# Two residual layers of blocked attention, gated recurrence and gated mixing

A Trainium2 kernel in Tile, and a series of changes to it. Each change is traced through the code, then its result is given.

For each of two layers the kernel walks three groups of three 128-token tiles; the second group holds the sample tile. Each group's projections are TensorE products of a high part and a low part, and generator lanes for attention (`lane_c`), the gated recurrence (`lane_b`) and the gated token mix (`lane_a`) advance one step per `tick`. Rows 2 and 3 of `mix` come from `lane_b` and rows 4 to 7 from `zc`, and an output product over all eight rows feeds the residual sum and the norm. PSUM is shared as two `mm` slots and six `ax` slots, and SBUF scratch is allocated by tag with a fixed slot count. The scheduler derives read and write dependencies from the traced code, while `acquire` and `release` add ordering edges for some rings.

## The inputs

The reference program's inputs, by name, type and shape:

~~~text
x_prompt: float32 [1, 1024, 1024]
x_sample: float32 [8, 16, 1024]
cache_k: float32 [2, 8, 128, 2, 64]
cache_v: float32 [2, 8, 128, 2, 64]
state_hgrn: float32 [2, 8, 4, 64, 64]
w_in: float32 [2, 1024, 3072]
ln_v_g: float32 [2, 256]
ln_v_b: float32 [2, 256]
w_s: float32 [2, 4, 128, 128]
b_s: float32 [2, 4, 128]
lb_param: float32 [2, 256]
norm_b_g: float32 [2, 64]
sinks: float32 [2, 8]
w_out: float32 [2, 1024, 1024]
ln_g: float32 [2, 1024]
ln_b: float32 [2, 1024]
~~~

## The kernel

This version passes the check below. Parts that the changes do not touch are left out, as marked.

~~~python
import numpy as np
from contextlib import ExitStack
import concourse.bass as bass
import concourse.tile as tile
from concourse import mybir
from concourse._compat import with_exitstack
F32 = mybir.dt.float32
F32R = mybir.dt.float32r
BF16 = mybir.dt.bfloat16
U32 = mybir.dt.uint32
AF = mybir.ActivationFunctionType
ALU = mybir.AluOpType
AX = mybir.AxisListType
PSUM = bass.MemoryType.PSUM
DRAM = bass.MemoryType.DRAM
DEPTH = 2
D = 1024
P = 128
CB = 256
ALPHA = float((2 * DEPTH) ** 0.25)
LN_EPS = 1e-5
RMS_EPS = 1e-6
TINY = float(2.0 ** -60)
NWST = 4
WDVE = ((1, 2), (1, 3), (1, 2, 3), (1,), (1,), (1, 3))
NB1 = 3
NC4 = 3
PPT = 1
NEA = 3
WDVE0 = (0, 1, 2, 3)
ACT_NORM = (3, 2, 4, 4, 1, 0)
POOL_OPS = ('mgzfy', 'mDrVyf', 'mgDrzVXQfw', 'mgzf', 'mgDrVyf', 'mgrVQfw')
NMM = 2
NAX = 6
WP = 4000
LPT = 3
AY = 5
AYL = 1
NWARM = 13
LNM = ('DAD', 'DAD', 'DAD', 'DAD', 'DPD', 'SSS')
LATT = 5
GROUPS = ((0, 1, 2), (3, 4, "s"), (5, 6, 7))
SG = 1
P0 = 'K Q0 Q1 -BX +C +X I F Q +B ZB U Z -C C0 C1 +N -X V +A'
PN = 'K Q0 Q1 -BX +C O0 O1 O2 O3 +X F Q U I +B ZB Z -C C0 C1 +N -X V +A'
PL = 'K Q0 Q1 -BX +C O0 O1 O2 O3 +X U F Q I +B ZB Z -X V +A -C C0 C1'
LEVELS = (32, 16, 8, 4)
_O = {}
# ... lines 49 to 54 left out
NCONST = _off
NTMP = 512
NPRM = 22
def _constants():
    c = np.zeros((128, NCONST), np.float32)
    def put(n, a):
        o, w = _O[n]
        c[:, o:o + w] = a
    j = np.arange(128)[:, None]
    m = j % 64
    i = np.arange(64)[None, :]
    put("idn", np.eye(128))
    put("mAp", i // 8 > m // 8)
# ... lines 68 to 71 left out
    pos = np.concatenate([512 + np.tile(np.arange(16), 8), np.arange(1024)]).astype(np.float32)
    ang = (pos[:, None] * inv[None, :]).astype(np.float32).astype(np.float64)
    cos, sin = np.cos(ang), np.sin(ang)
    lay = lambda a: a.reshape(9, 128, 16).transpose(1, 0, 2).reshape(128, 144)
    put("cos", lay(np.concatenate([cos, cos], 1)))
    put("sin", lay(np.concatenate([-sin, sin], 1)))
    put("bo", (16 * (j // 64) == np.arange(32)[None]))
    put("par", (j // 16 % 2 == np.arange(2)[None]))
    put("mh", -0.5)
    put("b8", (j // 16 == np.arange(8)[None]))
    t = np.arange(128)
    put("rmp", (t % 64 != 0)[None])
    put("rms", (t % 16 != 0)[None])
    return c
@with_exitstack
def body(ctx: ExitStack, tc: tile.TileContext, A, O, cst):
    nc = tc.nc
    act, dve, pool, pe = nc.scalar, nc.vector, nc.gpsimd, nc.tensor
    kp = ctx.enter_context(tc.tile_pool(name="kp", bufs=1))
    sp = ctx.enter_context(tc.tile_pool(name="sp", bufs=1))
    ps_mm = ctx.enter_context(tc.tile_pool(name="ps_mm", bufs=NMM, space=PSUM))
    ps_ax = ctx.enter_context(tc.tile_pool(name="ps_ax", bufs=NAX, space=PSUM))
    dp = ctx.enter_context(tc.tile_pool(name="dp", bufs=1, space=DRAM))
    uid = [0]
    def T(tag, shape, bufs, dt=F32):
        uid[0] += 1
        return sp.tile(shape, dt, tag=tag, bufs=bufs, name=f"{tag}_{uid[0]}")
    def K(name, shape, dt=F32):
        return kp.tile(shape, dt, tag=name, name=name)
    def MM(shape):
        uid[0] += 1
        return ps_mm.tile(shape, F32, tag="mm", name=f"mm_{uid[0]}")
    def AXT(shape):
        uid[0] += 1
        return ps_ax.tile(shape, F32, tag="ax", name=f"ax_{uid[0]}")
    def copy(o, i):
        return act.activation(o, i, AF.Copy)
    rings = {}
    def acquire(tag, bufs, *writers):
        r = rings.setdefault(tag, [0, []])
        r[0] += 1
        k = r[0] - 1 - bufs
        if k >= 0:
            for w in writers:
                tc.add_manual_dep(w.ins, r[1][k].ins.name, mybir.DependencyInfo(
                    mybir.DependencyClass.NoSync, mybir.DependencyReason.SCHED_ONLY), reason="ring order")
    def release(tag, ins, n=1):
        rings[tag][1] += [ins] * n
    def tt(e, o, a, b, op):
        return e.tensor_tensor(o, a, b, op=op)
    def split(hi, lo, src, lo_eng):
        copy(hi, src)
        tt(lo_eng, lo, src, hi.bitcast(F32), ALU.subtract)
    tmpc = T("t3k", [P, NTMP], 5)
    nc.sync.dma_start(tmpc[:, 0:P], cst[:, 0:P])
    ct = K("ct", [P, NCONST - NTMP])
    def C(n):
        o, w = _O[n]
        return ct[:, o - NTMP:o - NTMP + w]
    m4, b4 = C("m4").bitcast(U32), C("b4").bitcast(U32)
    idn, mab = K("idn", [P, P]), K("mab", [P, NTMP - P], BF16)
    copy(idn, tmpc[:, 0:P])
    bo, par, mh = C("bo"), C("par"), C("mh")
    W4 = K("W4", [P, 4, 2, P])
    pool.memset(W4, 0.0)
    cosT = C("cos").rearrange("p (t c) -> p t c", c=16)
    sinT = C("sin").rearrange("p (t c) -> p t c", c=16)
    mrow = K("mrow", [1, 320], BF16)
    dve.memset(mrow[:, 0:64], 1.0)
    dve.memset(mrow[:, 64:128], 0.0)
    dve.memset(mrow[:, 128:192], 1.0)
    dve.memset(mrow[:, 192:320], -1e30)
    m_lo, m_hi, m_neg = mrow[:, 0:128], mrow[:, 64:192], mrow[:, 192:320]
    prm, nsink = K("prm", [P, NPRM]), K("nsink", [P, 18])
    sinkP, nsinkP = (a[:, 0:16].rearrange("p (l h) -> p l h", l=2) for a in (prm, nsink))
    sinkS, nsinkS = prm[:, 16:18], nsink[:, 16:18]
    lbt = prm[:, 18:22].rearrange("p (q l) -> p q l", q=2)
    lbm, lbe = K("lbm", [P, 2]), K("lbe", [P, 2, DEPTH])
    lbd, lb, lbo = K("lbd", [P, 2]), K("lb", [P, 2]), K("lbo", [P, 2])
    def params():
        nc.sync.dma_start(tmpc[:, P:], cst[:, P:NTMP])
        nc.sync.dma_start(ct, cst[:, NTMP:])
        dve.tensor_copy(mab, tmpc[:, P:])
        nc.sync.dma_start(prm, A["prm"])
        dve.tensor_scalar(nsink, prm[:, 0:18], -1.0, None, ALU.mult)
        tt(dve, lbm, lbt[:, :, 0], lbt[:, :, 1], ALU.max)
        tt(dve, lbe, lbt, lbm.unsqueeze(2).to_broadcast([P, 2, DEPTH]), ALU.subtract)
        act.activation(lbe, lbe, AF.Exp)
        tt(dve, lbd, lbe[:, :, 0], lbe[:, :, 1], ALU.add)
        dve.reciprocal(lbd, lbd)
        tt(dve, lb, lbe[:, :, 1], lbd, ALU.mult)
        dve.tensor_scalar(lbo, lb, -1.0, 1.0, ALU.mult, ALU.add)
    x1 = dp.tile([9 * P, D], F32, tag="x1", name="x1")
    def xrows(l, t):
        if l > 0:
            i = 0 if t == "s" else t + 1
            return x1[i * P:(i + 1) * P, :]
        return A["x_sample"].rearrange("b t d -> (b t) d") if t == "s" else A["x_prompt"][0, t * P:(t + 1) * P, :]
    def load_xT(tiles, parts=1):
        r = []
        for t in tiles:
            xr = T("xrow", [P, D], 3)
            src, w = A["xT"][:, 0 if t == "s" else t + 1].rearrange("p k t -> p (k t)"), D // parts
            for i in range(parts):
                nc.sync.dma_start(xr[:, i * w:(i + 1) * w], src[:, i * w:(i + 1) * w])
            r.append(xr)
        return r
    def yrows(l, t):
        if l + 1 < DEPTH:
            i = 0 if t == "s" else t + 1
            return x1[i * P:(i + 1) * P, :]
        return O["y_sample"].rearrange("b t d -> (b t) d") if t == "s" else O["y_prompt"][0, t * P:(t + 1) * P, :]
    lay = {l: {} for l in range(DEPTH)}
    def setup_out(l):
        d = lay[l]
        for n, k in (("ln_g", "lng"), ("ln_b", "lnb")):
            d[k] = T(k, [P, D], 1)
            nc.sync.dma_start(d[k], A[n][l].partition_broadcast(P))
    def setup_b(l):
        d = lay[l]
        ng = T("ng", [P, 64], 1)
        nc.sync.dma_start(ng, A["norm_b_g"][l].partition_broadcast(P))
        dve.tensor_scalar(ng, ng, 0.25, None, ALU.mult)
        S = T("S", [P, 2, 64], 2)
        acquire("S", 1, dve.memset(S, 0.0))
        d["ng"], d["S"] = ng, S
    def setup_a(l):
        d = lay[l]
        for n, k in (("ln_v_g", "vg"), ("ln_v_b", "vb")):
            d[k] = T(k, [P, 256], 1)
            nc.sync.dma_start(d[k], A[n][l].partition_broadcast(P))
        d["bs"] = T("bs", [P, 2, P], 1)
        nc.sync.dma_start(d["bs"], A["bs"][l])
        rs = T("wst", [P, 4, 16], NWST)
        acquire("wst", NWST, nc.sync.dma_start(rs.rearrange("p g i -> p (g i)"), A["wss"][l].rearrange("j g i -> j (g i)").unsqueeze(0).to_broadcast([8, 16, 64])))
        wsP, wsS = T("wsP", [P, 4, P], 1), T("wsS", [P, 4, P], 1)
        d["wsP"], d["wsS"] = wsP, wsS
        nc.sync.dma_start(wsP, A["wsT"][l])
        yield
        dve.memset(wsP[64:128, :, 0:64], 0.0)
        up = tt(pool, wsS.rearrange("p g (c j) -> p g c j", c=8), rs.unsqueeze(2).to_broadcast([P, 4, 8, 16]),
                C("b8").unsqueeze(1).unsqueeze(3).to_broadcast([P, 4, 8, 16]), ALU.mult)
        release("wst", up)
    def plan(n):
        if n == 0:
            return P0.split()
        return (PL if n == 5 else PN).split()
    order = [(l, g) for l in range(DEPTH) for g in range(3)]
    IN_COLS = {"K": 2304, "Q0": 1792, "Q1": 2048, "F": 1024, "Q": 768, "I": 1280, "ZB": 1536, "V": 256, "C0": 2560,
# ... lines 221 to 245 left out
                def piece(kk=kk, st=st, tag=tag, bufs=bufs, ld=ld):
                    hw, lw = wh[:, 2 * kk:2 * kk + 2, :], wl[:, 2 * kk:2 * kk + 2, :]
                    with tc.high_priority(offset=WP):
                        copy(hw, st)
                        up = tt(dve if kk in eng_lo else pool, lw, st, hw.bitcast(F32), ALU.subtract)
                    acquire(tag, bufs, ld)
                    release(tag, up)
                pieces.append(piece)
        wq.append((wh, wl))
    def do_pieces(k):
        for _ in range(min(k, len(pieces))):
            pieces.pop(0)()
    def next_w():
        do_pieces(99)
        w = wq.pop(0)
        issue_w()
        return w
    lanes = {"C": [], "B": [], "X": []}
    cur = [0]
    def eng(c):
        return pool if c in POOL_OPS[cur[0]] else dve
    def nna():
        return ACT_NORM[cur[0]]
    def step(name):
        lane = lanes[name]
        if lane:
            try:
                next(lane[0])
            except StopIteration:
                lane.pop(0)
                step(name) if name != "X" else None
    def drain(*names):
        while any(lanes[n] for n in names):
            for n in names:
                step(n)
    def tick():
        do_pieces(PPT)
        for n in ("C", "B", "X"):
            step(n)
    def prod(out, lh, ll, rh, rl, wmov, early=False):
        hh, wh, wl = (lh, rh), (ll, rh) if wmov else (lh, rl), (lh, rl) if wmov else (ll, rh)
        if early:
            seq = [(hh, 0), (hh, 1), (wh, 0), (hh, 2), (wh, 1), (hh, 3), (wh, 2), (wl, 0), (wh, 3), (wl, 1), (wl, 2), (wl, 3)]
            seq = [(ab, 2 * kk + i) for ab, kk in seq for i in range(2)]
        else:
            seq = [(ab, k) for ab in (hh, wh, wl) for k in range(8)]
        for n, ((a, b), k) in enumerate(seq):
            pe.matmul(out, a(k), b(k), start=n == 0, stop=n == 23)
    def tok_major(w, x, tt_, evac, early=False):
        ps = MM([P, CB])
        prod(ps, lambda k: x[0][:, k, tt_ * P:(tt_ + 1) * P], lambda k: x[1][:, k, tt_ * P:(tt_ + 1) * P],
             lambda k: w[0][:, k, :], lambda k: w[1][:, k, :], True, early)
        evac(ps)
        tick()
    def feat_major(w, x, u, evac):
        ps = MM([P, 384])
        prod(ps, lambda k: w[0][:, k, u * P:(u + 1) * P], lambda k: w[1][:, k, u * P:(u + 1) * P],
             lambda k: x[0][:, k, :], lambda k: x[1][:, k, :], False)
        evac(ps)
        tick()
    def silu2(ps, n, out=None):
        t = T("tanh", [P, 384], 1)[:, 0:n]
        act.activation(t, ps, AF.Tanh, scale=0.5)
        out = t if out is None else out
        dve.scalar_tensor_tensor(out, t, 1.0, ps, ALU.add, ALU.mult)
        return out
    def rstd(out, var, eps, scale=1.0):
        dve.tensor_scalar(out, var, scale, eps, ALU.mult, ALU.add)
        pool.tensor_tensor(out, out, mh[:, :out.shape[-1]], op=ALU.pow)
    kT = K("kT", [P, 4, 2, P], F32R)
    xh, xl = K("xh", [P, 8, 384], F32R), K("xl", [P, 8, 384], F32R)
    mixh, mixl = K("mixh", [P, 8, 384], F32R), K("mixl", [P, 8, 384], F32R)
    x, mix = (xh, xl), (mixh, mixl)
    def load_x(l, tiles):
        r = []
        for t in tiles:
            xr = T("xrow", [P, D], 3)
            nc.sync.dma_start(xr, xrows(l, t))
            r.append(xr)
        return r
    def build_x(l, xr, tl):
        for hf in range(2):
            o = (slice(None), slice(4 * hf, 4 * hf + 4), slice(tl * P, (tl + 1) * P))
            if l == 0:
                split(xh[o], xl[o], xr[:, 512 * hf:512 * hf + 512].rearrange("p (k t) -> p k t", k=4), eng("y"))
                continue
            ps = AXT([P, 4, P])
            for k in range(4):
                pe.transpose(ps[:, k, :], xr[:, (4 * hf + k) * P:(4 * hf + k + 1) * P], idn)
            split(xh[o], xl[o], ps, dve)
    def rope(l, t, qk):
        ti = 0 if t == "s" else t + 1
        a, b = T("otmp", [P, 10, 16], 1), T("rot", [P, 10, 16], 1)
        cb = cosT[:, ti:ti + 1, :].to_broadcast([P, 10, 16])
        s0 = sinT[:, ti:ti + 1, 0:8].to_broadcast([P, 10, 8])
        s1 = sinT[:, ti:ti + 1, 8:16].to_broadcast([P, 10, 8])
        tt(eng("r"), a, qk[:, :, 0:16], cb, ALU.mult)
        tt(eng("r"), b[:, :, 0:8], qk[:, :, 8:16], s0, ALU.mult)
# ... lines 344 to 349 left out
    def pair_transposes(ps, qk, j0, n):
        for j in range(n):
            pe.transpose(ps[:, j, :], qk[:, j0 + 2 * j:j0 + 2 * j + 2, :].rearrange("p h d -> p (h d)"), idn)
    def transposes(qk, slot):
        ps = AXT([P, P])
        pair_transposes(ps.unsqueeze(1), qk, 8, 1)
        for g in range(2):
            src = ps[64 * g:64 * g + 64]
            for o in range(2):
                hi = kT[64 * o:64 * o + 64, 2 * g, slot, :]
                copy(hi, src)
                tt(dve, kT[64 * o:64 * o + 64, 2 * g + 1, slot, :], src, hi.bitcast(F32), ALU.subtract)
        qT = T("qT", [P, 2, 4, P], 1, F32R)
        ps = AXT([P, 4, P])
        pair_transposes(ps, qk, 0, 4)
        for u in range(2):
            a, b = slice(64 * u, 64 * u + 64), slice(64 - 64 * u, 128 - 64 * u)
            copy(qT[a, u], ps[a])
            tt(dve, qT[b, u], ps[a], qT[a, u].bitcast(F32), ALU.subtract)
        return qT
    def scores(l, t, g, qT):
        first, so = t == 0, t % 2
        sl = slice(so * P, (so + 1) * P) if first else slice(0, 256)
        m = T("sm", [P, 20], 12)
        mx, nM, rs, es, rc = (m[:, 4 * i:4 * i + 4] for i in range(5))
        pss = []
        for j in range(2):
            ps = AXT([P, 2, 256])
            pss.append(ps)
            for hh in range(2):
                for c in range(2):
                    kk = kT[:, 2 * g + c, so, :] if first else kT[:, 2 * g + c, :, :].rearrange("p s k -> p (s k)")
                    pe.matmul(ps[:, hh, sl], qT[:, hh, 2 * g + j, :], kk, start=hh + c == 0, stop=False)
            pe.matmul(ps[:, :, so * P + 64:so * P + 128], m_lo, m_neg, start=False, stop=first)
            if not first:
                pe.matmul(ps[:, :, (1 - so) * P:(1 - so) * P + 64], m_hi, m_neg, start=False, stop=True)
            dve.tensor_reduce(mx[:, 2 * j:2 * j + 2], ps[:, :, sl], AX.X, ALU.max)
        gs = slice(4 * g, 4 * g + 4)
        dve.scalar_tensor_tensor(nM, mx, -0.125, nsinkP[:, l, gs], ALU.mult, ALU.min)
        tt(dve, es, sinkP[:, l, gs], nM, ALU.add)
        pt = T("c4", [P, 4, 256], NC4)
        acquire("c4", NC4, *[act.activation(pt[:, h, sl], pss[h // 2][:, h % 2, sl], AF.Exp, bias=nM[:, h:h + 1],
                                            scale=0.125, accum_out=rs[:, h:h + 1]) for h in range(4)])
        act.activation(es, es, AF.Exp)
        tt(dve, es, es, rs, ALU.add)
        dve.reciprocal(rc, es)
        for h in range(4):
            if h < nna():
                act.activation(pt[:, h, sl], pt[:, h, sl], AF.Copy, scale=rc[:, h:h + 1])
            else:
                dve.tensor_scalar(pt[:, h, sl], pt[:, h, sl], rc[:, h:h + 1], None, ALU.mult)
        return pt
    def p_transpose(pt, b, last):
        ps = AXT([P, 4, P])
        for h in range(4):
            tr = pe.transpose(ps[:, h, :], pt[:, h, b * P:(b + 1) * P], idn)
        pT = T("pT", [P, 4, P], 3)
        acquire("pT", 3, copy(pT, ps))
        if last:
            release("c4", tr)
        return pT
    def attend(g, pso, vv, pT, first, last, oT):
        for u in range(2):
            mm = pe.matmul(pso[64 * u:64 * u + 64], vv[:, g, :], pT[:, u::2, :], start=first, stop=last)
        release("pT", mm)
        if last:
            copy(oT[:, 2 * g:2 * g + 2, :], pso)
    def lane_c(l, tiles, qks, vvs, vprev, oT, vd):
        todo = [(tl, t) for tl, t in enumerate(tiles) if t != "s"]
        nt = len(todo)
        smp = nt < 3
        blocks = []
        for n, (tl, t) in enumerate(todo):
            for g in range(2):
                bs = [(1 - t % 2, vvs[tl - 1] if tl else vprev)] if t else []
                blocks.append((n, tl, t, g, bs + [(t % 2, vvs[tl])]))
        qT = transposes(qks[0], todo[0][1] % 2)
        yield
        pts, pps, pso = {}, {}, {}
        nb = len(blocks)
        for k in range(2 * nb + LATT):
            u, ph = divmod(k - LATT, 2)
            if 0 <= u < nb:
                n, tl, t, g, bs = blocks[u]
                if ph == 0:
                    pso[u] = AXT([P, 2, P])
                if ph < len(bs):
                    attend(g, pso[u], bs[ph][1], pps.pop((u, ph)), ph == 0, ph == len(bs) - 1,
                           oT[:, :, tl * P:(tl + 1) * P])
            u, ph = divmod(k - LPT, 2)
            if 0 <= u < nb:
                bs = blocks[u][4]
                if ph < len(bs):
                    pps[(u, ph)] = p_transpose(pts[u], bs[ph][0], ph == len(bs) - 1)
            u, ph = divmod(k, 2)
            if ph == 0 and u < nb:
                n, tl, t, g, bs = blocks[u]
                pts[u] = scores(l, t, g, qT)
                if g == 1 and n + 1 < nt:
                    qT = transposes(qks[todo[n + 1][0]], todo[n + 1][1] % 2)
            yield
        if smp:
            yield from attn_sample(l, qks[2], vd, oT[:, :, 2 * P:3 * P])
    def attn_sample(l, qk, vd, oT):
        ck, cv, vn = T("xrow", [P, 8, P], 3), T("xrow", [P, 8, P], 3), T("xrow", [16, 8, P], 3)
        nc.sync.dma_start(ck, A["ckT"][l])
        nc.sync.dma_start(cv, A["cv"][l])
        nc.sync.dma_start(vn, vd.rearrange("(b i) c -> i b c", i=16))
        buf = T("qT", [P, 768], 1)
        qT = buf[:, 0:512].rearrange("p (b j i) -> p b j i", b=8, i=16)
        kTn, sn = buf[:, 512:640], buf[:, 640:768].rearrange("p (b i) -> p b i", i=16)
        ps = AXT([P, 4, P])
        pair_transposes(ps, qk, 0, 4)
        copy(qT, ps.rearrange("p j (b i) -> p b j i", i=16))
        ps = AXT([P, P])
        pair_transposes(ps.unsqueeze(1), qk, 8, 1)
        copy(kTn, ps)
        yield
        psn = AXT([P, 8, 16])
        for b in range(8):
            for g in range(2):
                hp = slice(64 * g, 64 * g + 64)
                pe.matmul(psn[hp, b, :], qT[hp, b].rearrange("p j i -> p (j i)"), kTn[hp, b * 16:b * 16 + 16],
                          start=True, stop=True)
        copy(sn, psn)
        mxn = T("mxn", [P, 8], 1)
        dve.tensor_reduce(mxn, psn, AX.X, ALU.max)
        pts, pTs = {}, {}
        NB = 4
        for k in range(1, NB + 4):
            if 0 <= k - 4:
                p = k - 4
                pT = pTs.pop(p)
                pso = AXT([P, 2, 2, 2, 16])
                for b2 in range(2):
                    for g in range(2):
                        for q, (w, r) in enumerate(((cv, pT[:, b2, :]), (vn, pT[0:16, 2 + b2, :]))):
                            for u in range(2):
                                mm = pe.matmul(pso[64 * u:64 * u + 64, b2, g].rearrange("p r i -> p (r i)"),
                                               w[:, 2 * p + b2, 64 * g:64 * g + 64], r[:, 64 * g + 32 * u:64 * g + 32 * u + 32],
                                               start=q == 0, stop=q == 1)
                release("pT", mm)
                copy(oT[:, :, 32 * p:32 * p + 32].rearrange("p c (b i) -> p c b i", b=2),
                     pso.rearrange("p b g r i -> p (g r) b i"))
            if 0 <= k - 3 < NB:
                p = k - 3
                pt = pts.pop(p)
                ps = AXT([P, 4, P])
                for b2 in range(2):
                    pe.transpose(ps[:, b2, :], pt[:, b2, 0:128], idn)
                for b2 in range(2):
                    tr = pe.transpose(ps[0:16, 2 + b2, :], pt[:, b2, 128:144], idn)
                release("c4", tr)
                pT = pTs[p] = T("pT", [P, 4, P], 3)
                acquire("pT", 3, copy(pT[:, 0:2, :], ps[:, 0:2, :]), copy(pT[0:16, 2:4, :], ps[0:16, 2:4, :]))
            if 0 <= k - 1 < NB:
                p = k - 1
                ps = AXT([P, 2, P])
                for b2 in range(2):
                    for g in range(2):
                        hp = slice(64 * g, 64 * g + 64)
                        pe.matmul(ps[hp, b2, :], qT[hp, 2 * p + b2].rearrange("p j i -> p (j i)"),
                                       ck[hp, 2 * p + b2, :], start=True, stop=True)
                m = T("sm", [P, 20], 12)
                mx, nM, es, rc = (m[:, 2 * i:2 * i + 2] for i in range(4))
# ... lines 515 to 517 left out
                dve.tensor_scalar(nM, mx, -0.125, nsinkS[:, l:l + 1], ALU.mult, ALU.min)
                pt = pts[p] = T("c4", [P, 2, 144], NC4)
                acquire("c4", NC4, *[act.activation(pt[:, b, cs], src, AF.Exp, bias=nM[:, b:b + 1], scale=0.125,
                                                    accum_out=rs[:, b, q:q + 1])
# ... lines 522 to 529 left out
    def blk(a, s):
        return a.rearrange("p c (n s) -> p c n s", s=s)
    DG = ((0, 0), (1, 1), (0, 1), (1, 0))
    FE = ((0, 0), (0, 1), (1, 2), (3, 3))
    def hpre(t, tl, q2, kk, G):
# ... lines 535 to 538 left out
        CH = 16 if smp else 64
        Gt, qt, kt = G[:, :, sl], q2[:, :, sl], kk[:, :, sl]
        X, F = T("X", [P, 4, 2, P], 1), T("F", [P, 640], 1)
        QG = T("EG", [P, 2, P], 1)
        KD = F[:, 0:256].rearrange("p (c t) -> p c t", c=2)
# ... lines 544 to 547 left out
        E = F[:, 256:640].rearrange("p (c n e) -> p c n e", c=2, e=6)
        for i, (e0, w) in enumerate(FE):
            if w:
                tt(eng("g"), E[:, :, :, e0:e0 + w], g4[:, :, :, i:i + 1].to_broadcast([P, 2, 32, w]), g4[:, :, :, 0:w],
                   ALU.subtract)
        for i in range(4):
            tt(eng("D"), blk(W4[:, i], 4)[:, :, :, 0:i + 1], q4[:, :, :, i:i + 1].to_broadcast([P, 2, 32, i + 1]),
               k4[:, :, :, 0:i + 1], ALU.mult)
        act.activation(F, F, AF.Exp)
        act.activation(QG, Gt, AF.Exp)
        EG = T("egl", [P, 2, P // CH], 2)
        dve.tensor_copy(EG, blk(QG, CH)[:, :, :, CH - 1])
        xw = []
        for li, s in enumerate(levels):
            gv, xv = blk(Gt, 2 * s), blk(X[:, li], 2 * s)
            M = gv[:, :, :, s - 1:s].to_broadcast([P, 2, P // (2 * s), s])
# ... lines 564 to 578 left out
    def lane_b(l, tiles, q2, kk, G, zb, vts):
        d = lay[l]
        hs = [(h, slice((h % 2) * 64, (h % 2) * 64 + 64), h // 2) for h in range(4)]
        pre = hpre(tiles[0], 0, q2, kk, G)
        fin = None
        yield
        for tl, t in enumerate(tiles):
            X, F, EG, QG, KD = pre
            smp = t == "s"
            VS = vts[tl]
            sl = slice(tl * P, (tl + 1) * P)
            pst = AXT([P, 2, P])
            for c in range(2):
                pe.transpose(pst[:, c, :], KD[:, c, :], idn)
            kvt = T("kvt", [P, 2, P], 1)
            KDt = kvt.rearrange("p c t -> p (c t)")
            acquire("kvt", 1, copy(KDt, pst.rearrange("p c t -> p (c t)")))
            psw = AXT([P, 2, P])
            for q in range(4):
                pe.matmul(psw[32 * q:32 * q + 32], bo, W4[:, q // 2::2, q % 2, :], start=True, stop=True)
            w4s = T("t1b", [P, 2, P], NB1)
            copy(w4s, psw)
            i8 = 0 if smp else 2
            psA = [AXT([P, 2, 96]) for _ in range(2)]
            def xx(h, li, s):
                return X[(h % 2) * 64:(h % 2) * 64 + 64, li, h // 2, s]
            for c in range(2):
                for u, ch in DG:
                    cs = slice(64 * ch, 64 * ch + 64)
                    f = xx(2 * c + u, i8, cs)
                    pe.matmul(psA[u][cs, c, 0:64], f, f, start=True, stop=True)
            for c in range(2):
                for u in range(2):
                    for q in range(4):
                        cs = slice(32 * q, 32 * q + 32)
                        f = xx(2 * c + u, i8 + 1, cs)
                        mm = pe.matmul(psA[u][cs, c, 64:96], f, f, start=True, stop=True)
            if not smp:
                for h in range(4):
                    for a in range(4):
                        j, i = slice(32 * a, 32 * a + 16), slice(32 * a + 16, 32 * a + 32)
                        o = slice(a % 2 * 32 + 16, a % 2 * 32 + 32)
                        pe.matmul(psA[h % 2][j, h // 2, o], xx(h, 1, j), xx(h, 1, i), start=True, stop=True)
                    for a in range(2):
                        j, i = slice(64 * a, 64 * a + 32), slice(64 * a + 32, 64 * a + 64)
                        mm = pe.matmul(psA[h % 2][j, h // 2, 32:64], xx(h, 0, j), xx(h, 0, i), start=True, stop=True)
            release("X", mm)
            AQ = T("AQ", [P, 2, 4, 64], 1)
            AT = T("t1b", [P, 4, 64], NB1) if smp else AQ[:, 0]
            if smp:
                pool.memset(AQ, 0.0)
                qm = AQ.rearrange("p b h v -> p b (h v)").rearrange("p b (n s i) -> p b n s i", s=2, i=16)
                for b in range(2):
                    eng("q").tensor_copy(qm[:, b, :, b, :], QG.rearrange("p c (n s i) -> p (c n) s i", s=2, i=16)[:, :, b, :])
            mA = mab[:, 64:128] if smp else mab[:, 0:64]
            for u in range(2):
                au = AT.rearrange("p (c u) t -> p u c t", u=2)[:, u]
                tt(dve, au, psA[u][:, :, 0:64], mA.unsqueeze(1).to_broadcast([P, 2, 64]), ALU.mult)
                for w in range(2):
                    ws = slice(32 * w, 32 * w + 32)
                    dve.copy_predicated(au[:, :, ws], m4[:, ws].unsqueeze(1).to_broadcast([P, 2, 32]), psA[u][:, :, 64:96])
            if fin is not None:
                fin()
            psw = AXT([P, 2, P])
            for i in range(2):
                pe.transpose(psw[:, i, :], w4s[:, i, :], idn)
            w4 = psw.rearrange("p a t -> p (a t)").rearrange("p (i h s) -> p h i s", i=4, h=4)[:, :, :, 0]
            dve.copy_predicated(AT.rearrange("p h (n i) -> p h n i", i=4),
                                b4.rearrange("p (n i) -> p n i", i=4).unsqueeze(1).to_broadcast([P, 4, 16, 4]),
                                w4.unsqueeze(2).to_broadcast([P, 4, 16, 4]))
            def put_state(ch):
                o = slice(64 - 64 * ch, 128 - 64 * ch)
                for u in range(2):
                    sv, dst = d["S"][64 * u:64 * u + 64], VS[o, ch, u::2, :]
                    if "w" in POOL_OPS[cur[0]]:
                        pool.tensor_copy(dst, sv)
                    else:
                        copy(dst, sv)
            if smp:
                st = T("X", [P, 8, 2, 64], 1)
                acquire("X", 1, nc.sync.dma_start(st, A["st"][l]))
                vt = VS[:, 0].rearrange("p h v -> p (h v)")
                vm = F[:, 0:512].rearrange("p (u c) -> p u c", u=2)
                for u in range(2):
                    dve.tensor_scalar(vm[:, u, :], vt, par[:, u:u + 1], None, ALU.mult)
            else:
                copy(AQ[64:128, 1], AQ[64:128, 0])
                for u, ch in DG:
                    o = slice(64 - 64 * ch, 128 - 64 * ch)
                    eng("v").tensor_copy(AQ[o, ch, u::2, :], QG[64 * u:64 * u + 64, :, 64 * ch:64 * ch + 64])
                put_state(0)
            yield
            if not smp:
                psk = [AXT([P, 2, 64]) for _ in range(2)]
                for c in range(2):
                    for u, ch in DG:
                        h, cs = 2 * c + u, slice(64 * ch, 64 * ch + 64)
                        mk = pe.matmul(psk[ch][64 * u:64 * u + 64, c, :], KDt[cs, h * 64:(h + 1) * 64], VS[cs, ch, h, :],
                                       start=True, stop=True)
                release("kvt", mk)
                for ch in range(2):
                    S, Sn = d["S"], T("S", [P, 2, 64], 2)
                    for c in range(2):
                        up = dve.scalar_tensor_tensor(Sn[:, c, :], S[:, c, :], EG[:, c, ch:ch + 1], psk[ch][:, c, :],
                                                      ALU.mult, ALU.add)
                    d["S"] = Sn
                    if ch == 0:
                        put_state(1)
                if t == 7:
                    release("S", up)
                    nc.sync.dma_start(O["new_hgrn_prompt"][l], d["S"])
                yield
            pso = AXT([P, 4, 64])
            if smp:
                for h in range(4):
                    for ch in range(2):
                        cs = slice(64 * ch, 64 * ch + 64)
                        pe.matmul(pso[cs, h, :], AT[cs, h, :], vt[cs, h * 64:(h + 1) * 64], start=True, stop=True)
                qm = AQ.rearrange("p b h v -> p b (h v)").rearrange("p b (c t) -> p b c t", c=2)
                psb = [AXT([P, 2, 64]) for _ in range(2)]
                for c in range(2):
                    for u in range(2):
                        us = slice(64 * u, 64 * u + 64)
                        for b2 in range(2):
                            for q in range(4):
                                ts = slice(32 * q, 32 * q + 32)
                                pe.matmul(psb[u][ts, c, :], qm[us, b2, c, ts], st[us, 2 * q + b2, c, :],
                                          start=b2 == 0, stop=b2 == 1)
                o = T("t1b", [P, 4, 64], NB1)
                copy(o, pso)
                for u in range(2):
                    tt(dve, o[:, u::2, :], o[:, u::2, :], psb[u], ALU.add)
                yield
                for q in range(4):
                    psk = AXT([P, 2, 2, 64])
                    for b2 in range(2):
                        rows = slice(32 * q, 32 * q + 32)
                        for h, hp, c in hs:
                            mk = pe.matmul(psk[hp, b2, c, :], KDt[rows, h * 64:(h + 1) * 64],
                                           vm[rows, b2, h * 64:(h + 1) * 64], start=True, stop=True)
                    for b2 in range(2):
                        b = 2 * q + b2
# ... lines 721 to 726 left out
            else:
                for h in range(4):
                    for ch in range(2):
                        pe.matmul(pso[64 * ch:64 * ch + 64, h, :], AQ[:, ch, h, :], VS[:, ch, h, :], start=True, stop=True)
                o = pso
            sq, zr = T("t1b", [P, 4, 64], NB1), T("t1b", [P, 4, 64], NB1)
            act.activation(sq, o, AF.Square)
            ms, r4 = T("sm", [P, 4], 12), T("sm", [P, 4], 12)
            dve.tensor_reduce(ms, sq, AX.X, ALU.add)
            rstd(r4, ms, RMS_EPS, 1.0 / 256)
            tt(eng("c"), zr, zb[:, tl, :].rearrange("p (h v) -> p h v", h=4), r4.unsqueeze(2).to_broadcast([P, 4, 64]), ALU.mult)
            tt(dve, sq, o, zr, ALU.mult)
            if tl < 2:
                pre = hpre(tiles[tl + 1], tl + 1, q2, kk, G)
            yield
            def fin(y=sq, sl=sl):
                psy = AXT([P, 2, P])
                for c in range(2):
                    pe.transpose(psy[:, c, :], y[:, 2 * c:2 * c + 2, :].rearrange("p h v -> p (h v)"), idn)
                split(mix[0][:, 2:4, sl], mix[1][:, 2:4, sl], psy, dve)
        yield
        fin()
    def lane_a(l, g, v3, u3):
        d = lay[l]
# ... lines 751 to 753 left out
        for c in range(2):
            ps = AXT([P, 3, P])
            for a, b, m in runs:
                for tl in range(a, b):
# ... lines 758 to 782 left out
            def ev(ps):
                dve.scalar_tensor_tensor(ys[tl][:, cs], ys[tl][:, cs], ALPHA, ps, ALU.mult, ALU.add)
                dve.bn_stats(sts[tl][:, cb, :], ys[tl][:, cs])
                if cb == 3:
                    out_norm(l, t, ys[tl], sts[tl], LNM[op["n"]][tl])
# ... lines 788 to 826 left out
    def run_group(n, l, g, prev):
# ... lines 828 to 830 left out
        G = {}
        def kv():
# ... lines 833 to 839 left out
            for tl, t in enumerate(tiles):
                def ev(ps):
                    dve.tensor_copy(qks[tl][:, 8:10, :], ps[:, 0:128].rearrange("p (g d) -> p g d", g=2))
                    vv = vvs[tl].rearrange("p g d -> p (g d)")
                    copy(vv, ps[:, 128:256])
                    if t == "s":
                        nc.sync.dma_start(O["new_v_sample"][l].rearrange("b t g d -> (b t) (g d)"), vv)
                        G["vd"] = dp.tile([P, P], F32, tag=f"vd{l}", name=f"vd{l}")
                        nc.sync.dma_start(G["vd"], vv)
                    elif t == 7:
                        nc.sync.dma_start(O["new_v_prompt"][l, 0].rearrange("r g d -> r (g d)"), vv)
# ... lines 851 to 859 left out
                def ev(ps):
                    if t == "s":
                        copy(qks[tl][:, 0:8, :].rearrange("p (u r g) d -> p g r u d", u=2, g=2)[:, qb],
                             ps.rearrange("p (r u d) -> p r u d", r=2, u=2))
                    else:
                        copy(qks[tl][:, 4 * qb:4 * qb + 4, :], ps.rearrange("p (h d) -> p h d", h=4))
                    if qb == 1:
                        rope(l, t, qks[tl])
                tok_major(w, x, tl, ev)
        def start_c():
            G["oT"] = T("oT", [P, 4, 384], 1)
            vvs = G["vvs"]
            lanes["C"].append(lane_c(l, tiles, G["qks"], vvs, vlast[0], G["oT"], G.get("vd")))
            vlast[0] = vvs[2] if g != SG else vvs[1]
        def start_x():
            if g == 0:
                setup_b(l)
                lanes["X"].append(setup_a(l))
# ... lines 878 to 896 left out
        def qb_():
            w = next_w()
            for u in range(2):
                feat_major(w, x, u, lambda ps: silu2(ps, 384, G["q2"][:, u, :]))
        def ib():
            G["vts"] = [T("vt", [P, 2, 4, 64], 3) for _ in range(3)]
            w = next_w()
            for tl, t in enumerate(tiles):
                def ev(ps):
                    VS, v = G["vts"][tl], ps.rearrange("p (h v) -> p h v", h=4)
                    if t == "s":
                        copy(VS[:, 0], v)
                    else:
                        copy(VS[0:64, 0], v[0:64])
                        copy(VS[64:128, 1], v[64:128])
                tok_major(w, x, tl, ev)
        def start_b():
            lanes["B"].append(lane_b(l, tiles, G["q2"], G["kk"], G["G"], G["zb"], G["vts"]))
        def zb_():
            w = next_w()
            zb = G["zb"]
            for tl in range(3):
                def ev(ps):
                    silu2(ps, 256, zb[:, tl, :])
                    z4 = zb[:, tl, :].rearrange("p (h v) -> p h v", h=4)
                    tt(eng("f"), z4, z4, d["ng"].unsqueeze(1).to_broadcast([P, 4, 64]), ALU.mult)
                tok_major(w, x, tl, ev)
# ... lines 924 to 928 left out
                def ev(ps):
                    copy(v3[:, tl, :], ps)
                    st = T("sm", [P, 6], 12)
                    dve.bn_stats(st, v3[:, tl, :])
                    dve.bn_aggr(mv[:, tl, :], st)
# ... lines 934 to 944 left out
        def zc(cb):
            oT = G["oT"]
            w = next_w()
            for u in range(2):
                c = 2 * cb + u
                def ev(ps):
                    z = silu2(ps, 384)
                    y = oT[:, c, :]
                    dve.scalar_tensor_tensor(y, y, 0.5, z, ALU.mult, ALU.mult)
                    split(mix[0][:, 4 + c, :], mix[1][:, 4 + c, :], y, eng("z"))
                feat_major(w, x, u, ev)
        def next_x():
            if nxt:
                G["xrs"] = load_xT(GROUPS[nxt[1]]) if nxt[0] == 0 else load_x(nxt[0], GROUPS[nxt[1]])
        def ua():
            u3 = G["u3"] = T("u3", [P, 2, 384], 1)
            w = next_w()
            for u in range(2):
                feat_major(w, x, u, lambda ps: copy(u3[:, u, :], ps))
        def za():
            u3 = G["u3"]
            w = next_w()
            for u in range(2):
                def ev(ps):
                    z = silu2(ps, 384)
                    dve.scalar_tensor_tensor(u3[:, u, :], u3[:, u, :], 0.5, z, ALU.mult, ALU.mult)
                feat_major(w, x, u, ev)
        def start_a():
            lanes["X"].append(lane_a(l, g, G["v3"], G["u3"]))
# ... lines 974 to 988 left out
_OUTS = [("y_prompt", (1, 1024, 1024)), ("y_sample", (8, 16, 1024)), ("new_k_prompt", (2, 1, 128, 2, 64)),
# ... lines 990 to 1012 left out
def kernel(**inputs):
# ... lines 1014 to 1017 left out
    for n, a in _layout({n: np.asarray(a) for n, a in inputs.items()}).items():
        a = np.ascontiguousarray(a)
        arrays[f"in_{n}"] = a
        A[n] = nc.dram_tensor(f"in_{n}", a.shape, mybir.dt.from_np(a.dtype), kind="ExternalInput").ap()
    arrays["in_const"] = _constants()
    cst = nc.dram_tensor("in_const", (128, NCONST), F32, kind="ExternalInput").ap()
    for n, s in _OUTS:
        O[n] = nc.dram_tensor(f"out_{n}", s, F32, kind="ExternalOutput").ap()
# ... lines 1026 to 1034 left out
~~~

## The check

Each version is built for the chip and then run in the instruction-level simulator with its race detector on. The run must end, and the outputs must be finite and agree with the reference within bounds. A version can fail by a data race (a PSUM bank conflict among them), a semaphore race, a deadlock, NaN or inf, wrong values, a read of memory that it has not written, or a refusal by the build. The simulator fills memory that was never written with NaN and refuses most reads of bytes that still belong to an earlier tile. Tile gives a tile its slot at its first write; tiles of one tag take their slots in the order in which the code first writes them, while other ready work may be reordered; a deadlock over slots is found when the kernel is built.

## Change 1, to the kernel above

~~~diff
--- before.py
+++ after.py
@@ -136,12 +136,13 @@
     pool.memset(W4, 0.0)
     cosT = C("cos").rearrange("p (t c) -> p t c", c=16)
     sinT = C("sin").rearrange("p (t c) -> p t c", c=16)
-    mrow = K("mrow", [1, 320], BF16)
-    dve.memset(mrow[:, 0:64], 1.0)
-    dve.memset(mrow[:, 64:128], 0.0)
-    dve.memset(mrow[:, 128:192], 1.0)
-    dve.memset(mrow[:, 192:320], -1e30)
-    m_lo, m_hi, m_neg = mrow[:, 0:128], mrow[:, 64:192], mrow[:, 192:320]
+    msk = K("msk", [P, 194], BF16)
+    pool.memset(msk, 0.0)
+    pool.memset(msk[0:1, 0:64], 1.0)
+    pool.memset(msk[0:1, 128:192], 1.0)
+    pool.memset(msk[32:33, 64:128], 1.0)
+    pool.memset(msk[0:1, 192:193], -1e30)
+    pool.memset(msk[32:33, 193:194], -1e30)
     prm, nsink = K("prm", [P, NPRM]), K("nsink", [P, 18])
     sinkP, nsinkP = (a[:, 0:16].rearrange("p (l h) -> p l h", l=2) for a in (prm, nsink))
     sinkS, nsinkS = prm[:, 16:18], nsink[:, 16:18]
@@ -380,9 +381,14 @@
                 for c in range(2):
                     kk = kT[:, 2 * g + c, so, :] if first else kT[:, 2 * g + c, :, :].rearrange("p s k -> p (s k)")
                     pe.matmul(ps[:, hh, sl], qT[:, hh, 2 * g + j, :], kk, start=hh + c == 0, stop=False)
-            pe.matmul(ps[:, :, so * P + 64:so * P + 128], m_lo, m_neg, start=False, stop=first)
-            if not first:
-                pe.matmul(ps[:, :, (1 - so) * P:(1 - so) * P + 64], m_hi, m_neg, start=False, stop=True)
+            if first:
+                pe.matmul(ps[:, :, so * P + 64:so * P + 128], msk[:, 0:P],
+                          msk[:, 192:193].unsqueeze(2).to_broadcast([P, 2, 64]), start=False, stop=True)
+            else:
+                o = ps[:, :, 64:192].rearrange("p h (b k) -> p h b k", b=2) if so == 0 else \
+                    ps.rearrange("p h (b k) -> p h b k", b=4)[:, :, 0::3, :]
+                pe.matmul(o, msk[:, 64 * so:64 * so + P],
+                          msk[:, 192:194].unsqueeze(1).unsqueeze(3).to_broadcast([P, 2, 2, 64]), start=False, stop=True)
             dve.tensor_reduce(mx[:, 2 * j:2 * j + 2], ps[:, :, sl], AX.X, ALU.max)
         gs = slice(4 * g, 4 * g + 4)
         dve.scalar_tensor_tensor(nM, mx, -0.125, nsinkP[:, l, gs], ALU.mult, ALU.min)
@@ -425,17 +431,16 @@
                 blocks.append((n, tl, t, g, bs + [(t % 2, vvs[tl])]))
         qT = transposes(qks[0], todo[0][1] % 2)
         yield
-        pts, pps, pso = {}, {}, {}
+        pts, pps = {}, {}
         nb = len(blocks)
         for k in range(2 * nb + LATT):
             u, ph = divmod(k - LATT, 2)
             if 0 <= u < nb:
                 n, tl, t, g, bs = blocks[u]
-                if ph == 0:
-                    pso[u] = AXT([P, 2, P])
-                if ph < len(bs):
-                    attend(g, pso[u], bs[ph][1], pps.pop((u, ph)), ph == 0, ph == len(bs) - 1,
-                           oT[:, :, tl * P:(tl + 1) * P])
+                if ph == 1:
+                    pso = AXT([P, 2, P])
+                    for b in range(len(bs)):
+                        attend(g, pso, bs[b][1], pps.pop((u, b)), b == 0, b == len(bs) - 1, oT[:, :, tl * P:(tl + 1) * P])
             u, ph = divmod(k - LPT, 2)
             if 0 <= u < nb:
                 bs = blocks[u][4]
@@ -668,6 +673,8 @@
                     eng("v").tensor_copy(AQ[o, ch, u::2, :], QG[64 * u:64 * u + 64, :, 64 * ch:64 * ch + 64])
                 put_state(0)
             yield
+            if fin is not None:
+                fin()
             if not smp:
                 psk = [AXT([P, 2, 64]) for _ in range(2)]
                 for c in range(2):
~~~

The change replaces `mrow` with `msk` and one mask matmul, moves both `attend` calls to `ph == 1`, and adds a second `fin()` after a yield. Two things are to be checked: whether the `msk` slices mask the same query and key blocks for both values of `so`, and whether three `pT` slots hold every transpose that waits for its `attend`.

Row 0 of `msk` has ones in columns 0:64 and 128:192 and -1e30 in column 192. Row 32 has ones in 64:128 and -1e30 in column 193. All else is 0. For `so` = 0 the slice 0:128 gives row 0 to queries 0 to 63 and row 32 to the rest, over key blocks 64:128 and 128:192. For `so` = 1 the slice 64:192 exchanges the rows, and `0::3` selects keys 0:64 and 192:256. Both cases mask low queries from `so * P + 64` and high queries from `(1 - so) * P`, 64 keys each; `first` uses column 192 alone, on keys 64:128. The score matmuls already wrote those columns, so by the Trainium skill's PSUM page the mask adds.

Block `u` is transposed at steps 2u+3 and 2u+4 and attended at 2u+6, above that step's `p_transpose`. Waiting there are two `pT` tiles of `u` and one of `u+1`: three for three slots. One-part blocks only lower this. The extra `fin()` rewrites equal values from the same `sq`, which until then shares the three `t1b` slots with at most `w4s` and a sample pass's `AT`; the next `t1b` tile is first written below that call.

Verdict: it passes the check.

Result: the version passed the check.

## Change 2, to the kernel above

~~~diff
--- before.py
+++ after.py
@@ -431,11 +431,10 @@
             u, ph = divmod(k - LATT, 2)
             if 0 <= u < nb:
                 n, tl, t, g, bs = blocks[u]
-                if ph == 0:
-                    pso[u] = AXT([P, 2, P])
-                if ph < len(bs):
-                    attend(g, pso[u], bs[ph][1], pps.pop((u, ph)), ph == 0, ph == len(bs) - 1,
-                           oT[:, :, tl * P:(tl + 1) * P])
+                if ph == 1:
+                    pso = AXT([P, 2, P])
+                    for b in range(len(bs)):
+                        attend(g, pso, bs[b][1], pps.pop((u, b)), b == 0, b == len(bs) - 1, oT[:, :, tl * P:(tl + 1) * P])
             u, ph = divmod(k - LPT, 2)
             if 0 <= u < nb:
                 bs = blocks[u][4]
~~~

The change makes `lane_c` allocate `pso` and issue all of a block's `attend` calls together at `ph == 1`, instead of one per phase. Two things are to be checked: whether every `pT` release is recorded before the `acquire` that reuses its slot among three, and whether the last block still reaches `ph == 1` within `range(2 * nb + LATT)`.

The n-th `acquire` of `pT` indexes `r[1][n - 4]`, so n-3 releases must already be recorded. With two-part blocks, acquire 2u+1 falls at step 2u+3 and needs 2u-2 releases; blocks up to u-2 have attended by step 2u+2 and supply exactly that. Acquire 2u+2 falls at step 2u+4 and needs 2u-1; block u-1 attends in that same step, above `p_transpose`, and brings the count to 2u.

In the first group the two blocks of tile 0 have one part. Acquires four, five and six fall at steps 8, 9 and 10 and need 1, 2 and 3 releases; attends at steps 6, 8 and 10 have supplied 1, 2 and 4. Releases follow acquire order, so each edge names the tile whose slot returns.

The last block has `u = nb - 1`, and `ph == 1` needs `k` = 2(nb-1) + 1 + 5 = 2nb + 4. With `LATT = 5` the range ends on that index: 16 for six blocks, 12 for four. Its transposes finished at 2nb+2, so both `pps.pop` keys exist.

Verdict: it passes the check.

Result: the version passed the check.

## Change 3, on top of change 1

~~~diff
--- before.py
+++ after.py
@@ -642,8 +642,6 @@
                 for w in range(2):
                     ws = slice(32 * w, 32 * w + 32)
                     dve.copy_predicated(au[:, :, ws], m4[:, ws].unsqueeze(1).to_broadcast([P, 2, 32]), psA[u][:, :, 64:96])
-            if fin is not None:
-                fin()
             psw = AXT([P, 2, P])
             for i in range(2):
                 pe.transpose(psw[:, i, :], w4s[:, i, :], idn)
~~~

The change removes the `fin()` call that precedes the `w4s` transposes, leaving the one after the later yield and the one after the loop. Two things are to be checked: whether each tile's `fin` still runs once before `fin` is rebound, and whether `sq` keeps its `t1b` slot until the later call, with `w4s` and the sample tile's `AT` also allocated.

`fin` starts as `None`, so the first pass skips the call. `def fin(y=sq, sl=sl)` stands at the bottom of a pass, below the remaining call. The second pass therefore runs the first tile's closure, columns 0 to 127, before rebinding; the third pass runs columns 128 to 255; the `fin()` after the loop runs 256 to 383. The call sits above `if not smp:`, so a sample pass reaches it too. Rows 2 and 3 of `mix` get each column range once.

The tag `t1b` has `NB1 = 3` slots, and a slot returns only after every traced reader of its tile. In the sample pass `w4s` and `AT` are first written while the previous `sq` awaits its call. That pass's predecessor has finished with `zr`: its last reader is `tt(dve, sq, o, zr, ALU.mult)`. Held together are `sq`, `w4s` and `AT`, three for three slots. The next `t1b` tile, `o`, is written below both the `w4s` transposes and the call, so no first write waits on something that follows it. A non-sample pass holds only `sq` and `w4s` there.

Verdict: it passes the check.

Result: the version passed the check.
